# A change to a kernel

A Trainium2 kernel in raw Bass. Each change is traced through the code before it is run; then its result is given, and at the end why.

## The inputs

From the reference program:

~~~python
D_MODEL = 2048
BATCH = 1
SEQ = 256
DEPTH = 1
GRID_W = 64
CTX_LEN = 256
N_MIXERS = 3
N_LAYERS_A = (DEPTH + 2) // N_MIXERS
N_LAYERS_B = (DEPTH + 1) // N_MIXERS
N_LAYERS_C = DEPTH // N_MIXERS
NORM_EPS = 1e-6
ROPE_THETA = 10000.0
SSM_D_INNER = 2 * D_MODEL
SSM_HEAD_DIM = 64
SSM_HEADS = SSM_D_INNER // SSM_HEAD_DIM
SSM_STATE = 128
SSM_GROUPS = 8
SSM_CONV = 3
SSM_CHUNK = 128
SSM_CONV_DIM = SSM_D_INNER + 2 * SSM_GROUPS * SSM_STATE
SSM_IN_DIM = SSM_D_INNER + SSM_CONV_DIM + 2 * SSM_HEADS
HEAD_DIM = 128
WIN_HEADS = D_MODEL // HEAD_DIM
WIN_KV_HEADS = 4
WINDOW = 128
BLOCK = 128
DIFF_HEADS = D_MODEL // (2 * HEAD_DIM)
MOE_GROUPS = 4
MOE_EXPERTS_PER_GROUP = 8
MOE_EXPERTS = MOE_GROUPS * MOE_EXPERTS_PER_GROUP
MOE_TOP_K = 2
MOE_D_FF = D_MODEL // 4
MOE_BLOCK = 128
F32 = jnp.float32
kernel_name = "hybrid_ssd_swa_diffattn_hmoe_dit"
~~~

The reference program's inputs, by name, type and shape:

~~~text
x: float32 [1, 256, 2048]
c: float32 [1, 2048]
ctx: float32 [1, 256, 2048]
c_ctx: float32 [2048]
ada_w: float32 [1, 2048, 12288]
ada_b: float32 [1, 12288]
norm_g: float32 [1, 2, 2048]
ssm_w_in: float32 [1, 2048, 10368]
ssm_conv_w: float32 [1, 3, 6144]
ssm_conv_b: float32 [1, 6144]
ssm_a_log: float32 [1, 2, 64]
ssm_dt_bias: float32 [1, 2, 64]
ssm_d: float32 [1, 64]
ssm_norm_g: float32 [1, 4096]
ssm_w_out: float32 [1, 4096, 2048]
win_w_qkv: float32 [0, 2048, 3072]
win_q_g: float32 [0, 128]
win_k_g: float32 [0, 128]
win_sinks: float32 [0, 16]
win_w_out: float32 [0, 2048, 2048]
diff_w_qkv: float32 [0, 2048, 6144]
diff_q_g: float32 [0, 128]
diff_k_g: float32 [0, 128]
diff_lam: float32 [0, 4, 128]
diff_subln_g: float32 [0, 256]
diff_w_out: float32 [0, 2048, 2048]
moe_w_group: float32 [1, 2048, 4]
moe_b_group: float32 [1, 4]
moe_w_expert: float32 [1, 2048, 32]
moe_b_expert: float32 [1, 32]
moe_w_gate: float32 [1, 32, 2048, 512]
moe_w_up: float32 [1, 32, 2048, 512]
moe_w_down: float32 [1, 32, 512, 2048]
~~~

## The kernel

This version passes the check below. Parts that the changes do not touch are left out, as marked.

~~~python
from contextlib import ExitStack
import numpy as np
import concourse.bass as bass
from concourse import mybir
F32 = mybir.dt.float32
F32R = mybir.dt.float32r
I32 = mybir.dt.int32
U32 = mybir.dt.uint32
ALU = mybir.AluOpType
ACT = mybir.ActivationFunctionType
AX_X = mybir.AxisListType.X
P = 128
EPS = 1e-6
NEG = -1.0e30
CHUNKS = [("B", 0), ("C", 0), ("x", 0), ("z", 0), ("z", 1), ("x", 1), ("z", 2), ("z", 3), ("x", 2), ("x", 3)]
NCH = len(CHUNKS)
# ... lines 17 to 20 left out
NADA = 8
ADDS = [4 * j + 4 for j in range(NADA)]
NADD = ADDS[-1]
LOADS = [("w", 0), ("w", 1), ("a", 0), ("w", 2), ("w", 3), ("a", 1), ("w", 4), ("a", 2), ("w", 5),
# ... lines 25 to 28 left out
TAB = 64
RAW = 3
SLOTS = 64
def build(nc, t):
    D = t["x"].shape[2]
# ... lines 34 to 36 left out
    KC = D // P
    TT = L // P
    DI = t["ssm_norm_g"].shape[1]
    IC = DI // P
    HEADS = t["ssm_d"].shape[1]
    CD = t["ssm_conv_w"].shape[2]
    GN = (CD - DI) // 2
    GROUPS = GN // P
    R = HEADS // GROUPS
    GC = IC // GROUPS
# ... lines 47 to 49 left out
    ROWS = 2 * L
    RPAD = ROWS + SLOTS
    ADA1 = 2 * KC
    ADA2 = 4 * KC
    NB1 = ADA1 // 4
# ... lines 55 to 85 stand in the diff
    QW = KC // 2
# ... lines 87 to 90 left out
    w_in = t["ssm_w_in"][0].rearrange("(k p) n -> p k n", p=P)
    ada_w = t["ada_w"][0].rearrange("(k p) n -> p k n", p=P)
    def ada_tile(blk, q):
        return ada_w[:, 4 * q:4 * q + 4, bass.ds(512 * blk, 512)]
# ... lines 95 to 99 left out
    def w_in_at(g, n):
        kind, c = CHUNKS[n]
        return {"z": Z0 + 512 * g + P * c, "x": X0 + 512 * g + P * c, "B": B0 + P * g, "C": C0 + P * g}[kind]
# ... lines 103 to 106 left out
    def conv_col(g, n):
        kind, c = CHUNKS[n]
        return {"x": GC * g + c, "B": IC + g, "C": IC + GROUPS + g}[kind]
    with ExitStack() as ctx:
        def sb(name, shape, dt=F32):
            return ctx.enter_context(nc.sbuf_tensor(name, shape, dt))
        def sem(name):
            return ctx.enter_context(nc.semaphore(name))
        ident = sb("ident", [P, P])
        ones = sb("ones", [P, P])
# ... lines 117 to 120 left out
        packs = sb("packs", [P, 3, P])
        adab = packs[:, 0, 0:96]
# ... lines 123 to 130 left out
        arow = sb("arow", [P, 512])
# ... lines 132 to 138 left out
        rstd = sb("rstd", [P, 8])
# ... lines 140 to 145 left out
        def at(name, kb, shape, dt=F32):
            size = int(np.prod(shape[1:])) * 4
            assert kb * KB + size <= ARENA, name
            return nc.alloc_sbuf_tensor_at(name, shape, dt, offset=base + int(kb * KB))
        hTh = at("hTh", 0, [P, KC, T], F32R)
        hTl = at("hTl", 32, [P, KC, T], F32R)
        raw = at("raw", 64, [P, RAW, D])
# ... lines 153 to 178 left out
        sqr0 = at("sqr0", 186, [P, D])
        dtw = at("dtw", 144, [P, 8, T])
        a1rows = at("a1rows", 186, [P, 2, 512])
        cpad = at("cpad", 194, [P, KC, 32])
# ... lines 183 to 190 stand in the diff
        gate_b = at("gate_b", 164, [P, D])
        shift_c, scale_c = a2c[:, KC:2 * KC], a2c[:, 2 * KC:3 * KC]
        scale_p = at("scale_p", 190.75, [P, KC])
# ... lines 194 to 201 stand in the diff
        x1T = at("x1T", 172, [P, KC, L])
# ... lines 203 to 212 left out
        onehot = at("onehot", 32, [P, TT, ROWS], F32R)
        x1h = [at(f"x1h{i}", kb, [P, D], F32R) for i, kb in enumerate((36, 120))]
        x1l = at("x1l", 16, [P, TT, D], F32R)
        tokdiag = at("tokdiag", 36, [P, TT, 4, P])
        tokrow = at("tokrow", 40, [P, 4, L])
        xgT = at("xgT", 52, [P, KC, RPAD])
# ... lines 219 to 225 left out
        slot = at("slot", 193.5, [P, P])
        itab = at("itab", 188, [1, 6 * TAB], I32)
# ... lines 228 to 231 left out
        banks = [ctx.enter_context(nc.psum_tensor(f"bank{i}", [P, 512], F32)) for i in range(8)]
        TURN, CBK, STK = banks[3], banks[4], [banks[5], banks[4]]
        ADAK = banks[2]
# ... lines 235 to 238 left out
        mod_d = nc.dram_tensor("mod_d", (ADA2, P), F32, kind="Internal").ap()
# ... lines 240 to 244 left out
        s_raw = [sem(f"s_raw{i}") for i in range(RAW)]
# ... lines 246 to 250 left out
        s_rstd = sem("s_rstd")
# ... lines 252 to 261 left out
        s_lo = sem("s_lo")
# ... lines 263 to 302 left out
        s_xTA = sem("s_xTA")
# ... lines 304 to 310 stand in the diff
        s_a1T = sem("s_a1T")
        s_asum = sem("s_asum")
        s_aadd = sem("s_aadd")
        s_ads = sem("s_ads")
        s_yld = [sem(f"s_yld{i}") for i in range(GROUPS)]
        s_ysq = sem("s_ysq")
        s_yss = sem("s_yss")
        s_yt = sem("s_yt")
        s_ysum = sem("s_ysum")
        s_a2 = sem("s_a2")
        s_a2T = sem("s_a2T")
        s_a2r = sem("s_a2r")
        s_mod = sem("s_mod")
        s_modb = sem("s_modb")
# ... lines 325 to 335 left out
        s_tabr = sem("s_tabr")
        s_place = sem("s_place")
        s_rwl = sem("s_rwl")
        s_iota = sem("s_iota")
        s_xg = sem("s_xg")
        s_xgA = sem("s_xgA")
        s_tab = sem("s_tab")
# ... lines 343 to 361 left out
        def a_view(slot):
            return raw[:, slot, :].rearrange("p (k n) -> p k n", k=4)
        def w_view(ring, slot):
            return ring[:, slot, :].rearrange("p (k n) -> p k n", k=KC)
# ... lines 366 to 368 left out
        def front_sem(pos):
            j = FSLOT[pos]
            return s_raw[j] if j < RAW else s_fr[j - RAW]
        def raw_of(pos):
            return pos % RAW
# ... lines 374 to 381 stand in the diff
        def ring_d(kind, n):
            return raw_of(DPOS[(kind, n)]), 16 * (DPOS[(kind, n)] // RAW + 1)
        @block.sync
        def _(sp):
            def front_load(pos):
                kind, i = FTILES[pos]
                if kind == "s":
                    tile = front_tile(pos).rearrange("p (k c n) -> p k c n", k=4, c=4)
                    for c, col in enumerate((DT0, w_in_at(0, 0), w_in_at(0, 1), w_in_at(0, 2))):
                        sp.dma_start(tile[:, :, c, :], w_in[:, 4 * i:4 * i + 4, col:col + P]).then_inc(front_sem(pos), 16)
                    return
                sp.dma_start(front_tile(pos).rearrange("p (k n) -> p k n", k=4), ada_tile(A1_ORDER[i // 4], i % 4)).then_inc(front_sem(pos), 16)
            def front_free(pos):
                kind, i = FTILES[pos]
                if kind == "s":
                    sp.wait_ge(s_lo, i + 1)
# ... lines 398 to 402 left out
            for pos in range(FRONT):
                before = [q for q in range(pos) if FSLOT[q] == FSLOT[pos]]
                if before:
                    front_free(before[-1])
# ... lines 407 to 419 stand in the diff
                    src = w_in[:, :, bass.ds(g * 256 + g * 256, P)]
                elif kind == "w":
                    src = w_in[:, :, bass.ds(w_in_at(g, n), P)]
                else:
                    src = ada_tile(2 * g + (NB1 - 2 + n // 4), n % 4)
                sp.dma_start(a_view(raw_of(pos)) if kind == "a" else w_view(raw, raw_of(pos)), src).then_inc(s_raw[raw_of(pos)], 16)
            def slot_free(g, pos):
                kind, n = LOADS[pos]
# ... lines 428 to 440 stand in the diff
                for pos in range(RAW):
                    slot_free(g, len(LOADS) - RAW + pos)
                    group_load(g + 1, pos)
            group_loads(GROUPS - 1)
            def y_load(g, part):
# ... lines 446 to 448 left out
                sp.dma_start(dst[:, GC * g:GC * g + GC, :].bitcast(F32),
                             src[512 * g:512 * g + 512, :].rearrange("(c p) t -> p c t", p=P)).then_inc(s_yld[g], 16)
            for at_d, (kind, i) in enumerate(DLOADS):
# ... lines 452 to 456 left out
                if at_d < RAW:
                    slot_free(GROUPS - 1, len(LOADS) - RAW + at_d)
# ... lines 459 to 468 stand in the diff
                if i == RAW - 1:
                    sp.wait_ge(s_win, M_OUT)
                if RAW - 1 <= i < RAW + GROUPS - 4:
                    for g in ((1, 2) if i == RAW - 1 else (i - RAW + 3,)):
# ... lines 473 to 477 left out
                if i == OLAST[1] + 2:
                    sp.dma_start(x1[:, :, :], t["x"][0].rearrange("(t p) d -> p t d", p=P)).then_inc(s_xres, 16)
# ... lines 480 to 492 left out
            for j in range(2 * NQ):
# ... lines 494 to 497 left out
                if j == 3:
# ... lines 499 to 505 stand in the diff
                sp.dma_start(gate5_h[SLOTS * h:SLOTS * h + SLOTS, :, :],
                             mod_d[3 * KC:4 * KC, :].rearrange("(c h a) p -> h c (a p)", c=2, h=2)[h].partition_broadcast(SLOTS)).then_inc(s_g5, 16)
            sp.wait_ge(s_tab, 1)
            nblk = sp.value_load(itab[0:1, 2 * TAB:2 * TAB + 1], min_val=2, max_val=TAB)
# ... lines 510 to 527 left out
        def _(pool):
# ... lines 529 to 541 left out
            for i in range(2):
                rows = slice(HEADS * i, HEADS * (i + 1))
# ... lines 544 to 568 left out
            pool.wait_ge(s_a2r, 1)
            pool.dma_start(mod_d[:, :], a2row[:, :]).then_inc(s_mod, 16)
            y_stores(GROUPS - 1)
            pool.wait_ge(s_mod, 16)
            for i in range(2):
                pool.wait_ge(s_yst[i], 16 * 4 * GROUPS + 16)
# ... lines 575 to 600 stand in the diff
            pool.iota(iota_e[:, :], pattern=[[1, NE]], base=0, channel_multiplier=0,
                      allow_small_or_imprecise_dtypes=True).then_inc(s_iota, 1)
            pool.iota(iota_g[:, :], pattern=[[1, NG], [0, EPG]], base=0, channel_multiplier=0,
# ... lines 604 to 611 stand in the diff
            ab = t["ada_b"][0].rearrange("(a b) -> a b", b=P)
            cw = t["ssm_conv_w"][0].rearrange("s (a b) -> (s a) b", b=P)
            col = lambda v: v.rearrange("(a b) -> a b", b=P)
            act.dma_start(prow[96:112, 0, :], col(t["c"][0])).then_inc(s_pack, 16)
            act.dma_start(prow[112:128, 0, :], col(t["c_ctx"])).then_inc(s_pack, 16)
            act.dma_start(prow[0:96, 0, :], ab).then_inc(s_pack, 16)
            act.dma_start(prow[0:96, 1, :], cw[0:96, :]).then_inc(s_pack, 16)
            act.dma_start(prow[96:112, 1, :], col(t["norm_g"][0, 0])).then_inc(s_pack, 16)
            act.dma_start(prow[112:128, 1, :], col(t["norm_g"][0, 1])).then_inc(s_pack, 16)
            act.dma_start(prow[0:48, 2, :], cw[96:144, :]).then_inc(s_pack, 16)
            act.dma_start(prow[48:96, 2, :], col(t["ssm_conv_b"][0])).then_inc(s_pack, 16)
# ... lines 623 to 646 left out
            def conv_hi(g, n):
                m = NCH * g + (n + 1)
                slot, count = ring(g, "w", n)
# ... lines 650 to 668 left out
            def conv_first(g, n):
# ... lines 670 to 673 left out
                col = conv_col(g, n)
# ... lines 675 to 720 left out
            def steps(g, w, ssd):
                s = g - 1
                head = isinstance(g, int) and g == 0
# ... lines 724 to 776 left out
            def square(c0, c1, out, count):
                for tt in range(TT):
                    act.wait_ge(s_x1, count + (tt if c0 else 0))
                    act.wait_ge(s_ssq, 4 + tt + (2 if c0 else 0))
# ... lines 781 to 786 stand in the diff
            for nb in range(3):
                for h in range(2):
                    act.wait_ge(s_xT, 2 * nb + h + 1)
                    act.activation(x1T[:, 4 * nb + 2 * h:4 * nb + 2 * h + 2, :], banks[2 * nb + h][:, :].rearrange("p (k t) -> p k t", k=2),
                                   ACT.Copy).then_inc(s_xTA, 1)
            square(0, 1536, 2, 6)
# ... lines 793 to 800 stand in the diff
                               accum_out=rt[:, tt, 3, 8:9]).then_inc(s_gexp, 1)
# ... lines 802 to 810 stand in the diff
                for h in range(2):
                    act.wait_ge(s_gu[h], b * NQ + NQ)
                act.activation(gsb[:, :], banks[0][:, :], ACT.Copy).then_inc(s_gc, 1)
                act.wait_ge(s_gt, b + 1)
                act.activation(gtanh[:, :, :], banks[2][:, :].rearrange("p (f h n) -> p f h n", f=FC, h=2)[:, :, 0, :],
                               ACT.Tanh, scale=0.5).then_inc(s_th2, 1)
# ... lines 817 to 820 left out
        def _(dve):
# ... lines 822 to 887 left out
            def out_lo(i):
# ... lines 889 to 892 left out
                for j in range(4):
                    cols = slice(512 * j, 512 * j + 512)
# ... lines 895 to 899 left out
            def ada_terms(row, tile, j, done):
                for i in range(4):
                    column = cvec[:, 4 * (j % 4) + i, 0:1]
                    if j % 4 == 0 and i == 0:
                        dve.tensor_scalar(row[:, :], tile[:, i, :], column, None, ALU.mult).then_inc(s_aadd, 1)
                    else:
                        dve.wait_ge(s_aadd, done + (4 * j + i))
                        dve.scalar_tensor_tensor(row[:, :], tile[:, i, :], column, row[:, :], ALU.mult, ALU.add).then_inc(s_aadd, 1)
# ... lines 908 to 920 stand in the diff
                    dve.wait_ge(s_wh, j - 1)
                dve.tensor_tensor(wlo[:, j % 2, :], front_tile(FPOS["s", j]), whi[:, j % 2, :].bitcast(F32), ALU.subtract).then_inc(s_lo, 1)
# ... lines 923 to 937 left out
            def store(g, n):
                kind, c = CHUNKS[n]
# ... lines 940 to 1020 left out
            def drain(g, n):
# ... lines 1022 to 1031 left out
                col = conv_col(g, n)
# ... lines 1033 to 1074 left out
            def dt_columns():
                dve.wait_ge(s_dtT, 1)
                tk = tokm[:, :, :, :].rearrange("p a d h -> p (a d h)")
                dve.tensor_copy(tk[:, 0:512], banks[4][:, :])
                dve.tensor_copy(tk[:, 512:768], banks[5][:, 0:256]).then_inc(s_tokm, 1)
                dve.wait_ge(s_tokm, 1)
            def steps(g, w, ssd):
                s = g - 1
                head = isinstance(g, int) and g == 0
                for n in range(4 if head else 0, NCH):
                    if ssd and w and n == 4:
# ... lines 1086 to 1091 stand in the diff
                        drain(g, 4)
# ... lines 1093 to 1095 left out
                    if w and n + 1 == NCH:
                        if not (isinstance(g, int) and g == GROUPS - 1):
                            conv_lo(g + 1, 0)
                        else:
                            out_lo(0)
# ... lines 1101 to 1107 stand in the diff
                    if not w and n == 3:
                        dve.wait_ge(s_a2T, 1)
                        dve.tensor_copy(a2row, ADAK[0:ADA2, 0:P]).then_inc(s_a2r, 1)
                    if not w and n == 0:
                        store(s, NCH - 1)
                    if ssd and n == 0:
                        dve.tensor_copy(tokg[:, :, :, :], tokm[:, :, :, bass.ds(R * s, R)]).then_inc(s_tg, 1)
                        dve.wait_ge(s_prod, NCH * s + 2)
# ... lines 1116 to 1151 left out
                    if w and not head and n in ADA_BEFORE:
                        ada_sum(g, ADA_BEFORE[n])
                    if head and n == 7:
# ... lines 1155 to 1167 stand in the diff
                        weights(s, 0)
                    if w and n == 1:
                        conv_lo(g, 3)
# ... lines 1171 to 1179 stand in the diff
                steps(g, True, True)
# ... lines 1181 to 1187 left out
            def residual(nb):
                cols = slice(512 * nb, 512 * nb + 512)
# ... lines 1190 to 1193 left out
            def routing_weights():
                dve.wait_ge(s_rwl, 64)
                ch(dve.tensor_tensor(rprod[:, :, :], rw[:, :, :], shift_c.unsqueeze(2).broadcast_to([P, KC, NG + NE]), ALU.mult))
                dve.tensor_reduce(rsum[:, :], rprod[:, :, :].rearrange("p k n -> p n k"), AX_X, ALU.add).then_inc(s_rprep, 1)
# ... lines 1198 to 1210 stand in the diff
# ... lines 1211 to 1234 left out
            dve.tensor_scalar(ssq[:, 4:6], ssq[:, 4:6], 1.0 / D, EPS, ALU.mult, ALU.add).then_inc(s_mean, 1)
# ... lines 1236 to 1243 stand in the diff
            def done():
                dve.wait_ge(s_v, chained[0])
            CNT, START, NB, BEND, BBEG, OH, OFF, COL, T0, LAST, RUN, REND, RBEG, ROH, BRUN = range(15)
            dve.wait_ge(s_rprep, 3)
            dve.wait_ge(s_iota, 3)
# ... lines 1249 to 1254 stand in the diff
                lg = rt[:, tt, 0:2, :].rearrange("p a b -> p (a b)")
                inc(dve.scalar_tensor_tensor(rt[:, tt, 7, 0:NG], banks[2 + tt][:, 0:NG], rstd[:, 6 + tt:7 + tt], rbias[:, 0:NG],
                                             ALU.mult, ALU.add))
                inc(dve.scalar_tensor_tensor(lg[:, 0:NG + NE], banks[2 + tt][:, 0:NG + NE], rstd[:, 6 + tt:7 + tt], rbias[:, :],
# ... lines 1259 to 1284 left out
            for tt in range(TT):
                dve.tensor_tensor(rt[:, tt, 3, 9:10], rt[:, tt, 5, 1:2], rt[:, tt, 5, 0:1], ALU.subtract).then_inc(s_ediff, 1)
# ... lines 1287 to 1293 left out
            done()
# ... lines 1295 to 1302 stand in the diff
            ch(dve.tensor_tensor(rs[:, START, :], rs[:, START, :], rs[:, CNT, :], ALU.subtract))
# ... lines 1304 to 1314 left out
            for tt in range(TT):
                inc(dve.tensor_scalar(onehot[:, tt, :], iota_r[:, 0:ROWS], rt[:, tt, 6, 8:9], None, ALU.is_equal))
            done()
# ... lines 1318 to 1323 stand in the diff
            ch(dve.tensor_scalar(rs[:, NB, 0:2], rs[:, NB, 0:2], 1.0, None, ALU.max))
            ch(dve.tensor_tensor_scan(rs[:, BEND, :], rs[:, T0, :], rs[:, NB, :], 0.0, ALU.mult, ALU.add))
            ch(dve.tensor_tensor(rs[:, BBEG, :], rs[:, BEND, :], rs[:, NB, :], ALU.subtract))
# ... lines 1327 to 1347 left out
            inc(dve.tensor_reduce(rs[:, COL, 4:5], rs[:, LAST, :], AX_X, ALU.add))
            done()
            inc(dve.tensor_scalar(rs[:, COL, 5:6], rs[:, COL, 5:6], -1.0, 0.0, ALU.add, ALU.max))
# ... lines 1351 to 1366 stand in the diff
                r = rt[:, tt, 3, 10:11]
# ... lines 1368 to 1370 left out
            dve.wait_ge(s_xgA, KC)
            dve.wait_ge(s_iota, 5)
            dve.wait_ge(s_tab, 1)
            nblk = dve.value_load(itab[0:1, 2 * TAB:2 * TAB + 1], min_val=2, max_val=TAB)
            def rows_of(start):
                dve.tensor_copy(xe[:, :, :], xgT[:, :, bass.ds(start, SLOTS)]).then_inc(s_xe, 1)
# ... lines 1377 to 1391 left out
            def add_rows(b, tt):
                for nb in range(4):
                    cols = slice(512 * nb, 512 * nb + 512)
                    dve.wait_ge(s_cm[nb % 2], b * (2 * TT) + (2 * tt + nb // 2 + 1))
                    dve.tensor_tensor(x1[:, tt, cols], x1[:, tt, cols], banks[(1, 3, 6, 7)[nb]][:, :], ALU.add).then_inc(s_acc2, 1)
            def expert(b):
                both = banks[2][:, :].rearrange("p (f h n) -> p f h n", f=FC, h=2)
                first = isinstance(b, int)
# ... lines 1400 to 1423 left out
            dve.sem_inc(s_acc2, 12)
# ... lines 1425 to 1427 left out
            add_rows(nblk, 0)
# ... lines 1429 to 1435 stand in the diff
                last = pe.transpose(banks[3][:, P * i:P * i + P], prow[:, i, :], ident[:, :])
# ... lines 1437 to 1455 left out
            def part(j, c):
# ... lines 1457 to 1577 left out
            def c_times_b(g):
                pe.wait_ge(s_bT, g + 1)
                pe.wait_ge(s_prod, NCH * g + 2)
# ... lines 1581 to 1587 left out
            def row_sums(row, j):
                for i in range(4):
# ... lines 1590 to 1603 stand in the diff
                if q == 0:
                    pe.wait_ge((s_drain, s_a2r, s_stev, s_fin1)[nb], (NCH * GROUPS, 1, GROUPS, IC)[nb])
                if q == 0 and nb == 1:
                    pe.wait_ge(s_Tev, NTURN * GROUPS)
                pe.wait_ge(s_yld[q], 32)
                pe.wait_ge(s_hi, m + 1)
                for a, ring in ((yh, whi), (yl, whi), (yh, wlo)):
                    if ring is wlo:
                        last.then_inc(s_wh, 1)
                        pe.wait_ge(s_lo, m + 1)
# ... lines 1614 to 1619 left out
            def steps(g, w, ssd):
                s = g - 1
                head = isinstance(g, int) and g == 0
                for n in range(NSLAB if head else 0, NCH):
# ... lines 1624 to 1650 left out
                    if ssd and n in (3, 6):
                        y_chunk(s, 0 if n == 3 else 2)
# ... lines 1653 to 1658 stand in the diff
            with pe.Fori(1, GROUPS - 1) as g:
# ... lines 1660 to 1669 left out
            def logits(k0, k1):
                for k in range(k0, k1):
                    for tt in range(TT):
                        last = pe.matmul(banks[2 + tt][:, 0:NG + NE], x1T[:, k, P * tt:P * tt + P], rw[:, k, :], start=(k == 0), stop=(k == KC - 1))
                        if k == KC - 1:
# ... lines 1675 to 1681 stand in the diff
                    last.then_inc(s_yt, 1)
# ... lines 1683 to 1693 stand in the diff
                        pe.wait_ge(s_mean, 2)
# ... lines 1695 to 1697 left out
                    if nb == 1:
                        pe.wait_ge(s_a2r, 2)
# ... lines 1700 to 1704 left out
            turn_x1(3, 0)
# ... lines 1706 to 1711 stand in the diff
                pe.matmul(banks[2][:, 0:NE], ones[:, :], pick[:, tt, 2, :], start=(tt == 0), stop=(tt == 1))
# ... lines 1713 to 1732 stand in the diff
                    last.then_inc(s_tabr, 1)
            pe.wait_ge(s_tab, 1)
            nblk = pe.value_load(itab[0:1, 2 * TAB:2 * TAB + 1], min_val=2, max_val=TAB)
            def combine(b, tt):
                pe.wait_ge(s_gTb, b * 2)
                pe.wait_ge(s_osb, b * 2)
                for nb in range(4):
                    rows = slice(SLOTS * (nb % 2), SLOTS * (nb % 2) + SLOTS)
# ... lines 1741 to 1743 left out
            def expert(b):
                first = isinstance(b, int)
                if first:
                    run = 0
                    pe.wait_ge(s_xgA, KC)
                    rows = xgT[:, :, 0:SLOTS]
                else:
                    run = pe.value_load(itab[0:1, bass.ds(b + 4 * TAB, 1)], min_val=0, max_val=NE - 1)
                    pe.wait_ge(s_xe, b)
                    rows = xe
# ... lines 1754 to 1813 left out
~~~

## The check

Each version is built for the chip and then run in the instruction-level simulator with its race detector on. The run must end, and the outputs must be finite and agree with the reference within bounds. A version can fail by a data race, a semaphore race, a deadlock, NaN or inf, wrong values, a read of memory that it has not written, or a refusal by the build. The simulator fills memory that was never written with NaN and refuses most reads of bytes that still belong to an earlier tile.

## Change 1, to the kernel above

~~~diff
--- before.py
+++ after.py
@@ -55,31 +55,34 @@
     assert L == 256 and LC == 256 and R == 8 and GC == 4 and ADA2 == NADA * GROUPS and TT == 2
     FTILES = [("a", i) for i in range(8)] + [("s", 0)] + [("a", i) for i in range(8, 12)] + [("s", 1)] + [("a", i) for i in range(12, 20)]
     FTILES += [("s", 2)] + [("a", i) for i in range(20, 28)] + [("s", 3)] + [("a", i) for i in range(28, 32)]
-    FSLOT = [0, 1, 2, 3, 4, 5, 6, 0, 3, 1, 2, 4, 5, 6, 0, 3, 7, 8, 9, 10, 1, 2, 4, 5, 1, 0, 3, 7, 8, 1, 10, 4, 9, 2, 6, 0]
+    FSLOT = [0, 1, 2, 3, 4, 5, 6, 0, 3, 1, 2, 4, 5, 6, 0, 3, 7, 8, 9, 10, 1, 2, 4, 5, 6, 0, 3, 7, 8, 1, 10, 4, 9, 2, 6, 0]
     FRONT = len(FTILES)
     FINC = {"a": 16, "s": 64}
     FPOS = {x: pos for pos, x in enumerate(FTILES)}
     FCOUNT = [sum(FINC[FTILES[q][0]] for q in range(pos + 1) if FSLOT[q] == FSLOT[pos]) for pos in range(FRONT)]
     FLAST = {j: max(q for q in range(FRONT) if FSLOT[q] == j) for j in range(11)}
     NSLAB = 3
-    PRE = RAW * FSLOT.count(2) + 2
-    assert FRONT == ADA1 + 4 and FSLOT.count(0) == FSLOT.count(1) == FSLOT.count(2) + 1
+    PRE = RAW * FSLOT.count(2) + 1
+    assert FRONT == ADA1 + 4 and FSLOT.count(0) == FSLOT.count(1) + 1 == FSLOT.count(2) + 1
     assert len(FSLOT) == FRONT and all(FSLOT[FPOS["s", j]] >= RAW for j in range(4))
     BLOCK_PAIRS = [(j, NB1 // 2 + j) for j in range(NB1 // 2)]
     A1_ORDER = [blk for pair in BLOCK_PAIRS for blk in pair]
     SMALL = 9
-    LOOP0 = PRE + NCH - NSLAB
+    HEAD = [("w", n) for n in range(NSLAB, 9)] + [("a", 0), ("a", 1), ("w", 9), ("a", 2), ("a", 3)]
+    LOOP0 = PRE + len(HEAD)
     assert LOOP0 % RAW == 0 and len(LOADS) % RAW == 0
     DRAIN0 = LOOP0 + len(LOADS) * (GROUPS - 1)
-    HLAST = GROUPS - 1
+    HALFSET = NADD // 2
+    LAST = GROUPS - 1
     OTILES = [(nb, q) for nb in range(2) for q in range(GROUPS - 1)] + [(0, GROUPS - 1), (1, GROUPS - 1)]
     OTILES += [(nb, q) for nb in range(2, 4) for q in range(GROUPS)]
     NOT = len(OTILES)
     OLAST = {nb: max(i for i, x in enumerate(OTILES) if x[0] == nb) for nb in range(4)}
-    DTILE = (12, 14, 16, 18, 20, 22, 23, 25)
+    DTILE = {20: 4, 22: 5, 24: 6, 26: 7}
+    YSQ0 = 12
     DLOADS = []
     for i in range(NOT):
-        DLOADS += [("o", i)] + [("a", j) for j in range(NADA) if i == DTILE[j]]
+        DLOADS += [("o", i)] + ([("a", DTILE[i])] if i in DTILE else [])
     M_END = 1 + NCH * GROUPS + NOT
     M_OUT = 1 + NCH * GROUPS
     HALF = R // 2
@@ -183,8 +186,8 @@
         drow = at("drow", 196, [P, HEADS])
         yh = at("yh", 32, [P, IC, L], F32R)
         yl = at("yl", 0, [P, IC, L], F32R)
-        arow_d = [at(f"arow_d{i}", kb, [P, 512]) for i, kb in enumerate((180, 182))]
-        a2row_d = at("a2row_d", 196.25, [NADA, P])
+        arow_d = at("arow_d", 180, [P, 512])
+        a2row_d = at("a2row_d", 196.25, [4, P])
         ysq = at("ysq", 152, [P, 2, GC, L])
         a2c = arow[:, 0:ADA2]
         a2row = arow[0:ADA2, P:2 * P]
@@ -194,8 +197,6 @@
         shift_p = at("shift_p", 190.875, [P, KC])
         rprod = at("rprod", 161, [P, KC, NG + NE])
         rsum = at("rsum", 163.5, [P, NG + NE])
-        rstdB = at("rstdB", 191, [P, TT, P])
-        rrow = at("rrow", 44, [P, ROWS])
         x1 = at("x1", 136, [P, TT, D])
         xg2 = at("xg2", 120, [P, TT, D])
         sqr1 = at("sqr1", 154, [P, 1536])
@@ -304,7 +305,6 @@
         s_xTV = sem("s_xTV")
         s_x1h = sem("s_x1h")
         s_x1l = sem("s_x1l")
-        s_xgM = sem("s_xgM")
         s_yout = sem("s_yout")
         s_yst = [sem(f"s_yst{i}") for i in range(2)]
         s_a1e = sem("s_a1e")
@@ -374,8 +374,8 @@
         POS = {x: i for i, x in enumerate(LOADS)}
         DPOS = {x: DRAIN0 + i for i, x in enumerate(DLOADS)}
         def ring(g, kind, n):
-            if kind == "w" and isinstance(g, int) and g == 0:
-                pos = PRE + n - NSLAB
+            if isinstance(g, int) and g == 0:
+                pos = PRE + HEAD.index((kind, n))
                 return raw_of(pos), 16 * (pos // RAW + 1)
             pos = POS[(kind, n)]
             return raw_of(pos), 16 * (LOOP0 // RAW + (len(LOADS) // RAW) * (g - 1) + pos // RAW + 1)
@@ -407,13 +407,22 @@
                 elif FSLOT[pos] >= 7:
                     sp.wait_ge(s_xt, KC)
                 front_load(pos)
-            for n in range(NSLAB, NCH):
-                slot, count = ring(0, "w", n)
-                if n < NSLAB + RAW:
+            def head_free(i):
+                kind, n = HEAD[i]
+                if kind == "w":
+                    sp.wait_ge(s_lo, n + 2)
+                else:
+                    sp.wait_ge(s_aadd, ADDS[n])
+            for i, (kind, n) in enumerate(HEAD):
+                slot, count = ring(0, kind, n)
+                if i < RAW:
                     front_free(FLAST[slot])
                 else:
-                    sp.wait_ge(s_lo, n - RAW + 2)
-                sp.dma_start(w_view(raw, slot), w_in[:, :, bass.ds(w_in_at(0, n), P)]).then_inc(s_raw[slot], 16)
+                    head_free(i - RAW)
+                if kind == "w":
+                    sp.dma_start(w_view(raw, slot), w_in[:, :, bass.ds(w_in_at(0, n), P)]).then_inc(s_raw[slot], 16)
+                else:
+                    sp.dma_start(a_view(slot), ada_tile(2 * LAST + NB1, n)).then_inc(s_raw[slot], 16)
             def group_load(g, pos):
                 kind, n = LOADS[pos]
                 if kind == "w" and CHUNKS[n] == ("z", 0):
@@ -428,13 +437,13 @@
                 if kind == "w":
                     sp.wait_ge(s_lo, NCH * g + (n + 2))
                 else:
-                    sp.wait_ge(s_aadd, NADD * g + (ADDS[n] - NADD))
+                    sp.wait_ge(s_aadd, NADD * g + (ADDS[n] - HALFSET))
             def group_loads(g):
                 for pos in range(RAW, len(LOADS)):
                     slot_free(g, pos - RAW)
                     group_load(g, pos)
             for pos in range(RAW):
-                sp.wait_ge(s_lo, NCH - RAW + pos + 2)
+                head_free(len(HEAD) - RAW + pos)
                 group_load(1, pos)
             with sp.Fori(1, GROUPS - 1) as g:
                 group_loads(g)
@@ -459,10 +468,10 @@
                 elif DLOADS[at_d - RAW][0] == "o":
                     sp.wait_ge(s_lo, M_OUT + DLOADS[at_d - RAW][1] + 1)
                 else:
-                    sp.wait_ge(s_aadd, NADD * HLAST + ADDS[DLOADS[at_d - RAW][1]])
+                    sp.wait_ge(s_aadd, NADD * GROUPS - HALFSET + ADDS[DLOADS[at_d - RAW][1] - 4])
                 slot, _ = ring_d(kind, i)
                 if kind == "a":
-                    sp.dma_start(a_view(slot), ada_tile(2 * HLAST + NB1 + i // 4, i % 4)).then_inc(s_raw[slot], 16)
+                    sp.dma_start(a_view(slot), ada_tile(2 * LAST + NB1 + i // 4, i % 4)).then_inc(s_raw[slot], 16)
                     continue
                 nb, q = OTILES[i]
                 sp.dma_start(a_view(slot), w_out[:, 4 * q:4 * q + 4, 512 * nb:512 * nb + 512]).then_inc(s_raw[slot], 16)
@@ -499,7 +508,7 @@
                     sp.wait_ge(s_logit, TT)
                 up_gate(slice(0, 1), j)
             down(slice(0, 1), 1)
-            sp.wait_ge(s_xg, KC + 1)
+            sp.wait_ge(s_xg, KC)
             down(slice(0, 1), 0)
             sp.wait_ge(s_mod, 32)
             for h in range(2):
@@ -575,26 +584,8 @@
             pool.dma_start(gate_b[:, :], mod_d[0:KC, :].rearrange("a b -> (a b)").partition_broadcast(P)).then_inc(s_modb, 16)
             for i, dst in ((1, shift_p), (2, scale_p)):
                 pool.dma_start(dst[:, :], mod_d[KC * i:KC * i + KC, :].rearrange("(p a) b -> (p a b)", p=1).rearrange("(p c) -> p c", c=KC)).then_inc(s_modb, 16)
-            for g in range(GROUPS):
-                chunks = slice(GC * g, GC * g + GC)
-                pool.wait_ge(s_yld[g], 32)
-                if g > 0:
-                    pool.wait_ge(s_yss, g)
-                part = ysq[:, 1 if g == 0 else 0, :, :]
-                pool.tensor_tensor(part, yh[:, chunks, :].bitcast(F32), yl[:, chunks, :].bitcast(F32), ALU.add).then_inc(s_ysum, 1)
-                pool.wait_ge(s_ysum, g + 1)
-                if g == 0:
-                    pool.tensor_tensor(part, part, part, ALU.mult).then_inc(s_yss, 1)
-                    continue
-                pool.tensor_tensor(part, part, part, ALU.mult).then_inc(s_ysq, 1)
-                pool.wait_ge(s_ysq, g)
-                pool.tensor_tensor(ysq[:, 1, :, :], ysq[:, 1, :, :], part, ALU.add).then_inc(s_yss, 1)
-            pool.wait_ge(s_yss, GROUPS)
-            pool.tensor_tensor(ysq[:, 1, 0:2, :], ysq[:, 1, 0:2, :], ysq[:, 1, 2:4, :], ALU.add).then_inc(s_yss, 1)
-            pool.wait_ge(s_yss, GROUPS + 1)
-            pool.tensor_tensor(ysq[:, 1, 0, :], ysq[:, 1, 0, :], ysq[:, 1, 1, :], ALU.add).then_inc(s_yss, 1)
             pool.wait_ge(s_a2r, 2)
-            pool.dma_start(mod_d[ADA2 - NADA:ADA2, :], a2row_d[:, :]).then_inc(s_mod, 16)
+            pool.dma_start(mod_d[ADA2 - 4:ADA2, :], a2row_d[:, :]).then_inc(s_mod, 16)
             pool.wait_ge(s_win, M_END)
             pool.iota(iota_r[:, :], pattern=[[1, RPAD]], base=0, channel_multiplier=0,
                       allow_small_or_imprecise_dtypes=True).then_inc(s_iota, 1)
@@ -604,8 +595,7 @@
                       allow_small_or_imprecise_dtypes=True).then_inc(s_iota, 1)
             pool.affine_select(out=strict[:, :], in_=ones[:, :], compare_op=ALU.is_gt, fill=0.0, base=0,
                                pattern=[[1, P]], channel_multiplier=-1).then_inc(s_iota, 1)
-            pool.wait_ge(s_x1h, 1)
-            pool.tensor_tensor(x1l[:, 1, :], x1[:, 1, :], x1h[1][:, :].bitcast(F32), ALU.subtract).then_inc(s_x1l, 1)
+            pool.wait_ge(s_place, TT)
             pool.memset(xgT[:, :, ROWS:RPAD], 0.0).then_inc(s_iota, 1)
         @block.scalar
         def _(act):
@@ -781,6 +771,11 @@
                     act.activation(sqr1[:, 0:c1 - c0], x1[:, tt, c0:c1], ACT.Square, accum_out=ssq[:, out + tt:out + tt + 1]).then_inc(s_ssq, 1)
             for i in range(NCH + 1, NOT):
                 out_hi(i)
+                if 0 <= i - YSQ0 - 1 < GROUPS:
+                    g = i - YSQ0 - 1
+                    part = ysq[:, 1 if g == 0 else 0, :, :]
+                    act.wait_ge(s_ysum, g + 1)
+                    act.activation(part, part, ACT.Square).then_inc(s_ysq, 1)
                 if i == OLAST[2] + 2:
                     act.wait_ge(s_mean, 2)
                     act.activation(rms[:, 4:6], ssq[:, 0:2], ACT.Sqrt).then_inc(s_rms, 1)
@@ -793,8 +788,10 @@
             square(1536, 2048, 6, 7)
             act.wait_ge(s_mean, 4)
             act.activation(rms[:, 6:8], ssq[:, 4:6], ACT.Sqrt).then_inc(s_rms, 1)
-            for tt in range(TT):
-                act.activation(x1h[1 - tt][:, :], x1[:, 1 - tt, :], ACT.Copy).then_inc(s_x1h, 1)
+            act.wait_ge(s_rstd, 3)
+            for q in range(4):
+                act.activation(x1h[1][:, 512 * q:512 * q + 512], x1[:, 1, 512 * q:512 * q + 512], ACT.Copy, scale=rstd[:, 7:8]).then_inc(s_x1h, 1)
+            act.activation(x1h[0][:, :], x1[:, 0, :], ACT.Copy, scale=rstd[:, 6:7]).then_inc(s_x1h, 1)
             for tt in range(TT):
                 act.wait_ge(s_gmax, tt + 1)
                 act.activation(rt[:, tt, 3, 0:NG], rt[:, tt, 0, 0:NG], ACT.Exp, bias=rt[:, tt, 2, 8:9],
@@ -802,9 +799,11 @@
             for tt in range(TT):
                 act.wait_ge(s_ediff, tt + 1)
                 act.activation(rt[:, tt, 3, 10:11], rt[:, tt, 3, 9:10], ACT.Exp).then_inc(s_eexp, 1)
+            act.wait_ge(s_modb, 48)
             for k in range(KC):
-                act.wait_ge(s_xgM, k + 2)
-                act.activation(xgT[:, k, 0:ROWS], xgT[:, k, 0:ROWS], ACT.Identity, bias=shift_p[:, k:k + 1]).then_inc(s_xgA, 1)
+                act.wait_ge(s_xg, k + 1)
+                act.activation(xgT[:, k, 0:ROWS], banks[4 + k % 4][:, :], ACT.Identity, scale=scale_p[:, k:k + 1],
+                               bias=shift_p[:, k:k + 1]).then_inc(s_xgA, 1)
             act.wait_ge(s_tab, 1)
             nblk = act.value_load(itab[0:1, 2 * TAB:2 * TAB + 1], min_val=2, max_val=TAB)
             def expert(b):
@@ -908,13 +907,16 @@
             def ada_sum(g, j):
                 slot, count = ring(g, "a", j)
                 dve.wait_ge(s_raw[slot], count)
+                if isinstance(g, int) and g == 0:
+                    ada_terms(arow, a_view(slot), j, 0)
+                    return
                 if j % 4 == 0:
                     dve.wait_ge(s_asum, 2 * g + (j // 4 - 1))
-                ada_terms(arow, a_view(slot), j, NADD * g - NADD)
+                ada_terms(arow, a_view(slot), j, NADD * g - HALFSET)
             def ada_sum_d(j):
                 slot, count = ring_d("a", j)
                 dve.wait_ge(s_raw[slot], count)
-                ada_terms(arow_d[j // 4], a_view(slot), j, NADD * HLAST)
+                ada_terms(arow_d, a_view(slot), j, NADD * GROUPS - NADD)
             def slab_lo(j):
                 dve.wait_ge(s_hi, j + 1)
                 if j >= 2:
@@ -1086,6 +1088,9 @@
                         finish(s, 0)
                         finish(s, 1)
                         differences(s, 1)
+                    if head and n == 8:
+                        dt_columns()
+                        ada_sum(0, 0)
                     if w and n + 1 < NCH and n not in (2, 5) and not (head and n == 4):
                         conv_lo(g, n + 1)
                     if w and n == 4:
@@ -1101,7 +1106,7 @@
                     if not w and n not in (0, 2, 3):
                         out_lo(n)
                     if not w and n == 1:
-                        dve.wait_ge(s_ads, 2 * HLAST + 1)
+                        dve.wait_ge(s_ads, 2 * GROUPS)
                         dve.tensor_copy(a2c, adab[:, ADA1:ADA1 + ADA2]).then_inc(s_a2, 1)
                         dve.wait_ge(s_a2, 1)
                         dve.scalar_tensor_tensor(a2c[:, 2 * KC:3 * KC], a2c[:, 2 * KC:3 * KC], 1.0, g1col, ALU.add, ALU.mult).then_inc(s_a2, 1)
@@ -1155,13 +1160,18 @@
                         dve.wait_ge(s_dw, 1)
                         dve.tensor_tensor(dtw[:, WX, 0:LC], dtw[:, WX, 0:LC], dtw[:, SP_, L:T], ALU.mult).then_inc(s_dec, 1)
                     if w and n != 4:
+                        if head and n == 8:
+                            ada_sum(0, 1)
+                        if head and n == 9:
+                            ada_sum(0, 2)
+                            ada_sum(0, 3)
                         drain(g, n)
+                    if head and n == 9:
+                        ada_columns(0, 0)
                     if head and n == 4:
                         dt_softplus()
                     if head and n == 5:
                         dt_scan()
-                    if head and n == 8:
-                        dt_columns()
                     if w and not head and n == 9:
                         ada_columns(g, 1)
                     if ssd and w and n == 1:
@@ -1171,9 +1181,29 @@
                     if w and not head and n in ADA_AFTER:
                         ada_sum(g, ADA_AFTER[n])
             def ada_columns(g, j):
-                dve.wait_ge(s_asum, 2 * g + j)
-                col = packs[:, 0, bass.ds(GROUPS * g + (ADA1 + 4 * j - GROUPS), 4)]
+                if isinstance(g, int) and g in (0, GROUPS):
+                    dve.wait_ge(s_asum, 2 * g + (g == 0))
+                    first = ADA1 + ADA2 - 8 + 4 * (g == GROUPS)
+                    col = packs[:, 0, first:first + 4]
+                else:
+                    dve.wait_ge(s_asum, 2 * g + j)
+                    col = packs[:, 0, bass.ds(GROUPS * g + (ADA1 + 4 * j - GROUPS), 4)]
                 dve.tensor_tensor(col, ADAC[:, 8 * j:8 * j + 8:2], col, ALU.add).then_inc(s_ads, 1)
+            def squares(g):
+                if g > 0:
+                    dve.wait_ge(s_ysq, g)
+                if g > 1:
+                    dve.tensor_tensor(ysq[:, 1, :, :], ysq[:, 1, :, :], ysq[:, 0, :, :], ALU.add).then_inc(s_yss, 1)
+                    dve.wait_ge(s_yss, g - 1)
+                if g < GROUPS:
+                    dve.wait_ge(s_yld[g], 32)
+                    chunks = slice(GC * g, GC * g + GC)
+                    dve.tensor_tensor(ysq[:, 1 if g == 0 else 0, :, :], yh[:, chunks, :].bitcast(F32), yl[:, chunks, :].bitcast(F32),
+                                      ALU.add).then_inc(s_ysum, 1)
+                    return
+                dve.tensor_tensor(ysq[:, 1, 0:2, :], ysq[:, 1, 0:2, :], ysq[:, 1, 2:4, :], ALU.add).then_inc(s_yss, 1)
+                dve.wait_ge(s_yss, GROUPS)
+                dve.tensor_tensor(ysq[:, 1, 0, :], ysq[:, 1, 0, :], ysq[:, 1, 1, :], ALU.add).then_inc(s_yss, 1)
             dve.wait_ge(s_const, 6)
             steps(0, True, False)
             with dve.Fori(1, GROUPS - 1) as g:
@@ -1198,13 +1228,15 @@
                 dve.tensor_tensor(rw[:, :, :], rw[:, :, :], scale_c.unsqueeze(2).broadcast_to([P, KC, NG + NE]), ALU.mult).then_inc(s_rprep, 1)
             for i in range(NCH, NOT):
                 out_lo(i)
+                if 0 <= i - YSQ0 <= GROUPS:
+                    squares(i - YSQ0)
                 if i - 1 in DTILE:
-                    ada_sum_d(DTILE.index(i - 1))
-                if i in (23, 28):
-                    ada_columns(GROUPS, i // 28)
+                    ada_sum_d(DTILE[i - 1])
                 if i == 29:
+                    ada_columns(GROUPS, 1)
+                if i == 30:
                     dve.wait_ge(s_a2T, 2)
-                    dve.tensor_copy(a2row_d[:, :], ADAK[0:NADA, P:2 * P]).then_inc(s_a2r, 1)
+                    dve.tensor_copy(a2row_d[:, :], ADAK[0:4, P:2 * P]).then_inc(s_a2r, 1)
                 if i == OLAST[0] + 2:
                     dve.wait_ge(s_modb, 48)
                 for nb in range(3):
@@ -1236,8 +1268,6 @@
             dve.wait_ge(s_rms, 3)
             dve.reciprocal(rstd[:, 6:8], rms[:, 6:8]).then_inc(s_rstd, 1)
             dve.wait_ge(s_rstd, 3)
-            for tt in range(TT):
-                dve.tensor_scalar(rstdB[:, tt, :], ones[:, :], rstd[:, 6 + tt:7 + tt], None, ALU.mult).then_inc(s_rstd, 1)
             def inc(ins):
                 chained[0] += 1
                 ins.then_inc(s_v, 1)
@@ -1249,6 +1279,13 @@
             dve.wait_ge(s_win, M_END)
             for tt in range(TT):
                 inc(dve.memset(rt[:, tt, 7, 0:8], NEG))
+            def x1_residue(tt, q0, q1):
+                for q in range(q0, q1):
+                    dve.wait_ge(s_x1h, 5 if tt == 0 else q + 1)
+                    cols = slice(512 * q, 512 * q + 512)
+                    dve.scalar_tensor_tensor(x1l[:, tt, cols], x1[:, tt, cols], rstd[:, 6 + tt:7 + tt], x1h[tt][:, cols].bitcast(F32),
+                                             ALU.mult, ALU.subtract).then_inc(s_x1l, 1)
+            x1_residue(1, 0, 3)
             dve.wait_ge(s_logit, TT)
             done()
             for tt in range(TT):
@@ -1295,8 +1332,7 @@
             for tt in range(TT):
                 dve.tensor_tensor(pick[:, tt, 2, :], pick[:, tt, 0, :], pick[:, tt, 1, :], ALU.add).then_inc(s_pick, 1)
             inc(dve.memset(rs[:, T0, :], 1.0))
-            dve.wait_ge(s_x1h, 2)
-            dve.tensor_tensor(x1l[:, 0, :], x1[:, 0, :], x1h[0][:, :].bitcast(F32), ALU.subtract).then_inc(s_x1l, 1)
+            x1_residue(1, 3, 4)
             dve.wait_ge(s_rank, 1)
             ch(dve.tensor_copy(rs[:, CNT, :], banks[2][:, 0:NE]))
             ch(dve.tensor_tensor_scan(rs[:, START, :], rs[:, T0, :], rs[:, CNT, :], 0.0, ALU.mult, ALU.add))
@@ -1318,6 +1354,7 @@
             for tt in range(TT):
                 dve.scalar_tensor_tensor(onehot[:, tt, :], iota_r[:, 0:ROWS], rt[:, tt, 6, 9:10], onehot[:, tt, :].bitcast(F32),
                                          ALU.is_equal, ALU.add).then_inc(s_place, 1)
+            x1_residue(0, 0, 4)
             ch(dve.tensor_scalar(rs[:, NB, :], rs[:, CNT, :], 0.0, None, ALU.is_gt))
             for q in range(1, L // SLOTS):
                 ch(dve.scalar_tensor_tensor(rs[:, NB, :], rs[:, CNT, :], float(q * SLOTS), rs[:, NB, :], ALU.is_gt, ALU.add))
@@ -1351,16 +1388,8 @@
             ch(dve.scalar_tensor_tensor(rs[:, COL, 1:2], pidx[:, 0:1], float(SLOTS), rs[:, COL, 3:4], ALU.mult, ALU.add))
             ch(dve.tensor_scalar(rs[:, COL, 1:2], rs[:, COL, 1:2], float(ROWS), None, ALU.min))
             dve.tensor_copy(rs[:, COL, 2:3], rs[:, BEND, NE - 1:NE]).then_inc(s_tabc, 1)
-            dve.wait_ge(s_xg, 1)
-            dve.tensor_copy(rrow[:, :], banks[1][:, :]).then_inc(s_xgM, 1)
-            dve.wait_ge(s_xgM, 1)
-            for k in range(KC):
-                dve.wait_ge(s_xg, k + 2)
-                dve.scalar_tensor_tensor(xgT[:, k, 0:ROWS], banks[4 + k % 4][:, :], scale_p[:, k:k + 1], rrow[:, :],
-                                         ALU.mult, ALU.mult).then_inc(s_xgM, 1)
-                if k == 11:
-                    dve.wait_ge(s_tabr, 1)
-                    dve.tensor_copy(itab[0:1, :], banks[3][0:1, 0:6 * TAB]).then_inc(s_tab, 1)
+            dve.wait_ge(s_tabr, 1)
+            dve.tensor_copy(itab[0:1, :], banks[3][0:1, 0:6 * TAB]).then_inc(s_tab, 1)
             for tt in range(TT):
                 dve.wait_ge(s_gexp, tt + 1)
                 dve.wait_ge(s_eexp, tt + 1)
@@ -1429,7 +1458,6 @@
             add_rows(nblk, 1)
         @block.tensor
         def _(pe):
-            pe.sem_inc(s_asum, 1)
             pe.wait_ge(s_const, 6)
             pe.wait_ge(s_pack, 16 * SMALL)
             for i in range(3):
@@ -1590,14 +1618,18 @@
                     last = pe.matmul(ADAC[:, 8 * j + 2 * i:8 * j + 2 * i + 1], row[:, P * i:P * i + P], ones[:, 0:1], start=True, stop=True)
                 last.then_inc(s_asum, 1)
             def ada_columns(g, j):
-                pe.wait_ge(s_aadd, NADD * g + (ADDS[4 * j + 3] - NADD))
-                pe.wait_ge(s_ads, 2 * g + (j - 1))
+                if isinstance(g, int) and g == 0:
+                    pe.wait_ge(s_aadd, HALFSET)
+                    pe.wait_ge(s_ads, 1)
+                else:
+                    pe.wait_ge(s_aadd, NADD * g + (ADDS[4 * j + 3] - HALFSET))
+                    pe.wait_ge(s_ads, 2 * g + j)
                 row_sums(arow, j)
-            def ada_columns_d(j):
-                pe.wait_ge(s_aadd, NADD * HLAST + ADDS[4 * j + 3])
-                pe.wait_ge(s_ads, 2 * HLAST + j + 1)
+            def ada_columns_d():
+                pe.wait_ge(s_aadd, NADD * GROUPS)
+                pe.wait_ge(s_ads, 2 * GROUPS)
                 pe.wait_ge(s_x1a, 4)
-                row_sums(arow_d[j], j)
+                row_sums(arow_d, 1)
             def out_tile(i):
                 nb, q = OTILES[i]
                 m = M_OUT + i
@@ -1653,6 +1685,8 @@
                         y_chunk(s, 1 if n == 3 else 3)
                     if w and n == (8 if head else 7):
                         c_times_b(g)
+                    if head and n == 9:
+                        ada_columns(0, 0)
                     if w and not head and n in COLS_AT:
                         ada_columns(g, COLS_AT[n])
             steps(0, True, False)
@@ -1675,7 +1709,7 @@
                             last.then_inc(s_logit, 1)
             for i in range(NCH, NOT):
                 if i == OLAST[2] + 2:
-                    pe.wait_ge(s_yss, GROUPS + 2)
+                    pe.wait_ge(s_yss, GROUPS + 1)
                     pe.wait_ge(s_x1a, 2)
                     for tt in range(TT):
                         last = pe.matmul(banks[0][:, tt:tt + 1], ysq[:, 1, 0, P * tt:P * tt + P], ones[:, 0:1], start=True, stop=True)
@@ -1683,11 +1717,11 @@
                     pe.wait_ge(s_rprep, 1)
                     pe.matmul(banks[1][:, 0:NG + NE], ones[:, :], rsum[:, :], start=True, stop=True).then_inc(s_yt, 1)
                 out_tile(i)
-                if i in (20, 26):
-                    ada_columns_d((i - 20) // 6)
+                if i == 27:
+                    ada_columns_d()
                 if i == 28:
                     pe.wait_ge(s_ads, 2 * GROUPS + 1)
-                    pe.transpose(ADAK[0:NADA, P:2 * P], adab[:, ADA1 + ADA2 - NADA:ADA1 + ADA2], ident[:, :]).then_inc(s_a2T, 1)
+                    pe.transpose(ADAK[0:4, P:2 * P], adab[:, ADA1 + ADA2 - 4:ADA1 + ADA2], ident[:, :]).then_inc(s_a2T, 1)
                 nb = i - OLAST[2] - 5
                 if 0 <= nb < 3:
                     if nb == 0:
@@ -1706,6 +1740,10 @@
             logits(6, 12)
             pe.wait_ge(s_xTV, 2)
             logits(12, KC)
+            def keep_running(count):
+                for _ in range(count):
+                    pe.matmul(banks[0][:, :], ident[:, :], x1[:, 0, 0:512], start=True, stop=True)
+            keep_running(5)
             pe.wait_ge(s_pick, TT)
             pe.wait_ge(s_iota, 4)
             for tt in range(TT):
@@ -1713,20 +1751,26 @@
             pe.matmul(banks[2][:, NE:2 * NE], strict[:, :], pick[:, 0, 2, :], start=True, stop=True)
             pe.matmul(banks[2][:, 2 * NE:3 * NE], ones[:, :], pick[:, 0, 2, :], start=True, stop=False)
             pe.matmul(banks[2][:, 2 * NE:3 * NE], strict[:, :], pick[:, 1, 2, :], start=False, stop=True).then_inc(s_rank, 1)
+            keep_running(4)
             pe.wait_ge(s_place, TT)
-            pe.wait_ge(s_rstd, 3 + TT)
-            for tt in range(TT):
-                last = pe.matmul(banks[1][:, :], rstdB[:, tt, :], onehot[:, tt, :].bitcast(F32), start=(tt == 0), stop=(tt == TT - 1))
-            last.then_inc(s_xg, 1)
-            pe.wait_ge(s_x1l, TT)
-            for k in range(KC):
-                if k >= 4:
-                    pe.wait_ge(s_xgM, k - 2)
-                for tt in range(TT):
-                    pe.matmul(banks[4 + k % 4][:, :], x1h[tt][:, k:D:KC], onehot[:, tt, :], start=(tt == 0), stop=False)
-                    last = pe.matmul(banks[4 + k % 4][:, :], x1l[:, tt, k:D:KC], onehot[:, tt, :], start=False, stop=(tt == TT - 1))
-                last.then_inc(s_xg, 1)
-                if k == 7:
+            pe.wait_ge(s_x1l, 4)
+            def gather(k, half, tt, start=False, stop=False):
+                rows = x1h[tt][:, k:D:KC] if half == 0 else x1l[:, tt, k:D:KC]
+                return pe.matmul(banks[4 + k % 4][:, :], rows, onehot[:, tt, :], start=start, stop=stop)
+            for k in range(4):
+                gather(k, 0, 1, start=True)
+                gather(k, 1, 1)
+                gather(k, 0, 0)
+            pe.wait_ge(s_x1l, 8)
+            for k in range(4):
+                gather(k, 1, 0, stop=True).then_inc(s_xg, 1)
+            for k in range(4, KC):
+                pe.wait_ge(s_xgA, k - 3)
+                gather(k, 0, 1, start=True)
+                gather(k, 1, 1)
+                gather(k, 0, 0)
+                gather(k, 1, 0, stop=True).then_inc(s_xg, 1)
+                if k == 10:
                     pe.wait_ge(s_tabc, 1)
                     for i, col in enumerate((0, 1, 2, 5, 6, 7)):
                         last = pe.matmul(banks[3][0:1, TAB * i:TAB * i + TAB], rs[:, 7, col:col + 1], ident[:, 0:TAB], start=True, stop=True)
~~~

### Trace

1. Hunks in diff order.
- Constants: FSLOT, PRE, HEAD, LOOP0, HALFSET, DTILE, YSQ0.
- Layout: one `arow_d`, `a2row_d` [4,P]; `rstdB`, `rrow` and `s_xgM` go.
- `ring` uses `HEAD.index` for group 0.
- SP: head loads, `s_aadd` thresholds, `s_xg` KC instead of KC+1.
- Pool: the y-square block goes; `mod_d` store of 4 rows; x1l[:,1] subtraction replaced by a wait on `s_place`.
- ACT: Square of `ysq`, x1h scaled by rstd in five instructions, xgT written straight from banks 4-7.
- DVE: head `ada_sum`, `squares`, `x1_residue`, earlier `dt_columns`, rrow/xgM code removed.
- PE: head `ada_columns`, `keep_running` on bank 0, regrouped `gather`.

2. Ring arithmetic. FSLOT holds slot 0 five times (0, 7, 14, 25, 35), slot 1 four times and slot 2 four times, so both sides of the assert hold. PRE = 3·4+1 = 13. HEAD has 6+5 = 11 entries and LOOP0 = 24, divisible by 3. The first head load is position 13, slot 1, count 16·5 = 80 = 64+16. Position 15 is slot 0, count 96 = 80+16. Group 1 position 0 is slot 0, after w9 at position 21. The counts agree.

3. Can the head loads deadlock? a0 (19) waits on w6, `s_lo` 8; a1 on w7, 9; w9 on w8, 10; a2 on a0, `s_aadd` 4; a3 on a1, 8. DVE at n=7 does `conv_lo(0, 8)`, the tenth `s_lo`. At n=8 it runs `ada_sum(0, 0)`, `conv_lo` 9, then `ada_sum(0, 1)`. At n=9 `conv_lo(1, 0)` needs group 1 position 0; SP has issued a2 and a3 by then and needs `s_lo` 11, already met. No cycle in the printed lines. The place of the dt transposes on PE is left out, but `c_times_b` at n=8 writes CBK, which is bank 4, the bank `dt_columns` reads.

4. ADA counters. The head gives `s_aadd` 16, groups 1-7 give 32 each (240), the drain 16 (256 = NADD*GROUPS). Drain base 224 with j=4, i=1 waits 241, right after the 241st increment. `s_asum`: head 1, loop 14, drain 1, total 16; DVE's drain wait is 2·8 = 16. `s_ads`: the earlier code's waits imply one increment in left-out lines; with it, head 2, loop 16, drain 17, matching `2 * GROUPS` and `2 * GROUPS + 1`. Group 1 j=0 waits `s_asum` 1, met by the head, so dropping the PE `sem_inc` is balanced. Blocks are 22 in the head, 8-21 in the loop, 23 in the drain; columns 88:92 and 92:96 match.

5. Drain order. DVE sums a7 at i=27 after `out_lo(27)`; PE `ada_columns_d` follows `out_tile(27)`; DVE columns come at i=29, and PE's transpose after tile 28 waits for `s_ads` 17. `out_lo(29)` needs only tile 27's buffer. DVE copies at i=30. `mod_d` rows 60:64 are stored after `s_mod` 16, and SP waits 32. No cycle.

6. Squares. DVE g=0 at i=12 writes `ysq[:, 1]` and raises `s_ysum`; ACT at i=13 squares in place, `s_ysq` 1. At i=13 DVE waits for 1 before writing `ysq[:, 0]`. For g=2 it waits `s_ysq` 2, adds, waits `s_yss` 1, then overwrites. g=8 at i=20 gives the seventh add, then two folds: 9 = GROUPS+1, PE's wait. `ysq` at 152-160 KB overlaps half of `dtw`; most readers of dtw are left out, and DVE itself has finished its final `steps` by then. Does sqr1 (154-160) clobber the sum? Its Square comes after `s_mean`, hence after PE's read at i=25. Closed.

7. `keep_running` writes bank 0 with start=True from x1 and ident, both long written. Bank 0's transposes were copied by ACT for the first x1T columns and, after `turn_x1(3, 0)`, by DVE, for which PE waited on `s_xTV` 2; the logits already consumed them. The next bank 0 user is the expert on the same engine. It closes.

8. x1h and x1l. ACT after `s_rstd` 3 writes x1h[1] in quarters, `s_x1h` 1-4, then `act.activation(x1h[0][:, :], ...).then_inc(s_x1h, 1)`, the fifth. DVE `x1_residue(1, 0, 3)` waits `s_x1h` 1, 2, 3; `x1_residue(1, 3, 4)` waits 4. These give `s_x1l` 4. Only `x1_residue(0, 0, 4)` waits 5, and it stands after the `s_place` increments.

9. PE then runs `pe.wait_ge(s_place, TT)`, `pe.wait_ge(s_x1l, 4)`, and for k in 0..3 issues `gather(k, 0, 1, start=True)`, `gather(k, 1, 1)` and `gather(k, 0, 0)`. The last reads `x1h[0][:, k:D:KC]`. Is ACT's write of x1h[0] ordered before it? `s_x1l` 4 carries `s_x1h` 4 only. `s_place` comes from DVE's one-hot instructions, ahead of the wait for 5. The wait for `s_x1l` 8, which would carry `s_x1h` 5, comes after these four reads.

10. Could another path order it? ACT issues the gate Exp after x1h[0], so a DVE wait on `s_gexp` or `s_eexp` before `s_place` would help. The printed waits on those two stand after the itab copy, far below the place instructions. Before `s_place` the last printed DVE waits are `s_rprep`, `s_iota`, `s_win`, `s_logit`, `s_x1h` up to 4, `s_rank` and its own `s_v`. PE's other waits are `s_pick` (DVE), `s_iota` (Pool) and `s_xTV`; none depends on the fifth x1h instruction. Some routing lines between are left out, and a wait there would change this. The old code had PE wait for `s_x1l` TT, behind `s_x1h` 2, hence both halves. The Trainium skill's architecture page says engines run in parallel and synchronize only through semaphores, so ACT probably finishing early is no order.

11. Remaining gather. Each k has its own bank of 4-7, so the interleaved groups do not clear each other's bits. k=4 waits `s_xgA` 1, the copy of bank 4. xgT operands shift_p and scale_p follow `s_modb` 48. `s_xg` totals 16 = KC.

12. Forecast: counters, ring and squares balance. The fault met first is PE reading x1h[0] with nothing printed ordering it after ACT's write: a data race reported by the detector even if timing keeps values right. The doubt lies in the left-out routing lines and the dtw overlap.

Verdict before the run: it fails with a data race (chance of passing: 27 in 100).

### Result

The version failed with a data race.

~~~text
RaceCondition: Single-core race (core 0)
READ(x1h0_115) without proper synchronization with prior op WRITE(x1h0_115) which is Activation instruction #499, but this READ is only synchronized with Activation instructions through #498.
Prior Instruction I-1772 : ACT Activation out=[dt.float32r@x1h0_115_set:[[2048, 128], [1, 2048]]] in=[dt.float32@x1_100_set:[[4096, 128], [1, 2048]], 0, dt.float32@rstd_set+6:[[8, 128], [1, 1]], 0] func=ActivationFunctionType.Copy  update:S[s_x1h]++1
Current Instruction I-7133 :  PE Matmult out=[dt.float32@bank4_set:[[512, 128], [1, 512]]] in=[dt.float32r@onehot_114_set:[[1024, 128], [1, 512]], dt.float32r@x1h0_115_set:[[2048, 128], [16, 128]]] start_tensor_calc=False stop_tensor_calc=False tile_size=(128, 128) tile_position=(0, 0) 
~~~

## Trying a fix

Steps 9 and 10 of the trace found this: the READ of x1h0_115 by the PE Matmult is `gather(k, 0, 0)` behind `s_x1l` 4, and Activation #499 is the fifth `s_x1h` increment, while PE is synchronized only through #498, the fourth. PE needs its own wait for 5.

~~~diff
--- before.py
+++ after.py
@@ -1755,4 +1755,5 @@
             pe.wait_ge(s_place, TT)
             pe.wait_ge(s_x1l, 4)
+            pe.wait_ge(s_x1h, 5)
             def gather(k, half, tt, start=False, stop=False):
                 rows = x1h[tt][:, k:D:KC] if half == 0 else x1l[:, tt, k:D:KC]
~~~

The count 5 is four quarters of x1h[1] plus the whole of x1h[0], so it carries Activation #499 to PE before the first gather. ACT reaches that instruction after `s_rstd` 3, which does not depend on the gather, so no cycle arises, and no count changes. The residues keep their `s_x1l` waits. What remains is a second fault behind this one, in the table copy, the xgT writes or the left-out lines. Chance of passing: 77 in 100.

The patched version passed the check.

The run confirms that the wait for `s_x1h` 5 cures the race and that no later fault stops the check; the patched version was not run on a chip. The forecast's "What remains is a second fault behind this one" can only name a risk, since the run showed none. The patch gives up an overlap: the two `x1h[1]` and `x1l` gathers of k=0 now also wait for `x1h[0]`. A wait just before the first `gather(k, 0, 0)` would keep it.

## Why change 1 failed

The deciding rule is that engines synchronize only through semaphores, from the Trainium skill's architecture page. Before the change PE waited for both halves of `x1l` ahead of all gathers, and each half was computed after its own `x1h` copy, so that one wait covered both operands. On a chip the read is equally unordered; a late ACT copy would give stale operands. Whether a chip's timing would expose it was not tested.

The trace in hindsight. The forecast was right. Step 9 decided it, with step 8's count of five `s_x1h` increments. Step 10 found no other printed path but left the omitted routing lines open; the message settles that. Step 3 leaned on left-out lines for the dt transposes, step 4 on an unseen `s_ads` increment, and step 6 on the unseen readers of `dtw`; the patched version keeps all of that code and passes, so under the simulator those doubts raise no failure.

To carry over. When a consumer's wait on a derived semaphore is split into an earlier, smaller count, check for each operand read before the later wait that the smaller count, or another wait before the read, still carries its producer's increment.
